# A change to a kernel

A Trainium2 kernel in Tile. Each change is traced through the code before it is run; then its result is given, and at the end why.

## The inputs

From the reference program:

~~~python
D_MODEL = 1024
BATCH = 1
SEQ = 1024
DEPTH = 2
GRID_W = 64
CTX_LEN = 256
N_FOURIER_GROUPS = 4
FOURIER_GROUP_DIM = D_MODEL // 8
FOURIER_WIDTH = N_FOURIER_GROUPS * FOURIER_GROUP_DIM
N_SGU_HEADS = 4
SGU_HEAD_DIM = D_MODEL // 8
SGU_WIDTH = N_SGU_HEADS * SGU_HEAD_DIM
CHUNK = 128
EVEN_IN_WIDTH = FOURIER_WIDTH + 2 * SGU_WIDTH
EVEN_OUT_WIDTH = FOURIER_WIDTH + SGU_WIDTH
NA_HEADS = 16
NA_HEAD_DIM = D_MODEL // NA_HEADS
WIN_H = 8
WIN_W = 16
D_FF = 2816
CONV_W = 3
N_MOD = 6
EPS = 1e-6
NEG_INF = -1e30
N_EVEN = (DEPTH + 1) // 2
N_ODD = DEPTH // 2
kernel_name = "hybrid_fourier_sgu_natten_dit"
_drawn_inputs = setup_inputs
def setup_inputs(seed: int = 0) -> dict:
    key = jax.random.key(seed)
    ks = jax.random.split(key, 24)
    nrm = jax.random.normal
    D = D_MODEL
    return {
        "x": nrm(ks[0], (BATCH, SEQ, D), jnp.float32),
        "c": nrm(ks[1], (BATCH, D), jnp.float32),
        "ctx": nrm(ks[2], (BATCH, CTX_LEN, D), jnp.float32),
        "c_ctx": nrm(ks[3], (D,), jnp.float32),
        "norm1_g": 1.0 + 0.1 * nrm(ks[4], (DEPTH, D), jnp.float32),
        "norm2_g": 1.0 + 0.1 * nrm(ks[5], (DEPTH, D), jnp.float32),
        "ada_w": 0.5 * D ** -0.5 * nrm(ks[6], (DEPTH, D, N_MOD * D), jnp.float32),
        "ada_b": 0.02 * nrm(ks[7], (DEPTH, N_MOD * D), jnp.float32),
        "even_w_in": D ** -0.5 * nrm(ks[8], (N_EVEN, D, EVEN_IN_WIDTH), jnp.float32),
        "even_w_s": CHUNK ** -0.5 * nrm(ks[9], (N_EVEN, N_SGU_HEADS, CHUNK, CHUNK), jnp.float32),
        "even_b_s": 1.0 + 0.1 * nrm(ks[10], (N_EVEN, N_SGU_HEADS, CHUNK), jnp.float32),
        "even_w_out": EVEN_OUT_WIDTH ** -0.5 * nrm(ks[11], (N_EVEN, EVEN_OUT_WIDTH, D), jnp.float32),
        "odd_w_qkv": D ** -0.5 * nrm(ks[12], (N_ODD, D, 3 * D), jnp.float32),
        "odd_q_g": 1.0 + 0.1 * nrm(ks[13], (N_ODD, NA_HEAD_DIM), jnp.float32),
        "odd_k_g": 1.0 + 0.1 * nrm(ks[14], (N_ODD, NA_HEAD_DIM), jnp.float32),
        "odd_rpb": 0.1 * nrm(ks[15], (N_ODD, NA_HEADS, 2 * WIN_H - 1, 2 * WIN_W - 1), jnp.float32),
        "odd_w_o": D ** -0.5 * nrm(ks[16], (N_ODD, D, D), jnp.float32),
        "ffn_w_up": D ** -0.5 * nrm(ks[17], (DEPTH, D, 2 * D_FF), jnp.float32),
        "ffn_conv_w": CONV_W ** -0.5 * nrm(ks[18], (DEPTH, CONV_W, D_FF), jnp.float32),
        "ffn_conv_b": 0.02 * nrm(ks[19], (DEPTH, D_FF), jnp.float32),
        "ffn_w_down": D_FF ** -0.5 * nrm(ks[20], (DEPTH, D_FF, D), jnp.float32),
    }
def setup_inputs(seed=0):
    import zlib
    import numpy as np
    out = dict(_drawn_inputs(seed))
    spreads = {}
    factors = {'ctx': 2.769,
     'even_b_s': 3.456,
     'odd_q_g': 8.0,
     'odd_k_g': 8.0,
     'odd_rpb': 29.066,
     'ffn_conv_b': 8.0}
    for name, (base, spread) in spreads.items():
        noise = np.random.default_rng([zlib.crc32(name.encode()), seed]).standard_normal(out[name].shape)
        drawn = base * np.exp(spread * noise) if base else spread * noise
        out[name] = __import__('jax').numpy.asarray(drawn.astype(out[name].dtype))
    for name, factor in factors.items():
        out[name] = (out[name] * factor).astype(out[name].dtype)
    return out
~~~

## The kernel

This version passes the check below. Parts that the changes do not touch are left out, as marked.

~~~python
import math
from contextlib import ExitStack
import concourse.bass as bass
import concourse.tile as tile
from concourse import mybir
from concourse.masks import make_identity
from concourse._compat import with_exitstack
F32 = mybir.dt.float32
F32R = mybir.dt.float32r
AF = mybir.ActivationFunctionType
ALU = mybir.AluOpType
PSUM = bass.MemoryType.PSUM
P = 128
D = 1024
KD = D // P
NL = 1024
NCX = 256
NMOD = 6
DFF = 2816
NF = DFF // P
# ... lines 21 to 25 left out
ROWS = 16
CB = 8
PASSES = ((0, 0), (0, 1), (1, 0))
def f32(ap):
    return ap.bitcast(F32)
class Half:
    def __init__(self, n, step, fresh, span, live, kept):
        self.n, self.step, self.fresh, self.span, self.live, self.kept = n, step, fresh, span, live, kept
HALVES = ((Half(256, 256, [(0, 0, 512, 0)], [(0, 0, 512, 0)], [(0, 0, 510, 0)], (508,)),
           Half(258, 258, [(0, 512, 512, 4)], [(0, 508, 516, 0)], [(0, 510, 514, 2)], (0,))),
          (Half(320, 324, [(0, 0, 512, 0), (1, 0, 128, 512)], [(0, 0, 512, 0), (1, 0, 128, 512)],
                [(0, 0, 510, 0), (1, 0, 126, 512)], (508, 636)),
           Half(324, 324, [(0, 512, 512, 4), (1, 128, 128, 520)], [(0, 508, 516, 0), (1, 124, 132, 516)],
                [(0, 510, 514, 2), (1, 126, 130, 518)], (0, 516))))
WIDTH = (4 * 258, 4 * 324)
# ... lines 41 to 47 stand in the diff
        return self.acc[:, NL:NL + NCX] if b == 2 else self.acc[:, b * 512:(b + 1) * 512]
    def add(self, k, b, x):
        self.n += 1
        self.lasts[b] = self.tmp[self.n % 2][:, :x.shape[1]]
        self.net.sq_add(k, self.cols(b), x, self.lasts[b])
    def get(self, b):
        return self.cols(b), self.lasts[b]
class Ffn:
# ... lines 56 to 70 stand in the diff
        self.w2 = net.width // 2
        self.acts, self.wds, self.raw, self.slots, self.hf = {}, {}, {}, {}, {}
# ... lines 73 to 83 stand in the diff
        lo = i // 14 * h.step
        return self.slabs[i % 14][:, lo:lo + h.n]
    def first_weights(self):
# ... lines 87 to 93 stand in the diff
        for j, a in enumerate(self.hfa):
            self.hf[j], self.hf[j + 4] = a[:, 0], a[:, 1]
        self.hf[3] = self.t([P, self.w2], "g", bufs=1)
        self.hf[7] = self.t([P, 8 * P], "wq", bufs=3)[:, :self.w2]
        for names in (("A00", "S2"), ("S1", "S4")):
            t = self.net.t(self.net.wpool, [P, 2, KD, P], "wh", F32R, bufs=2)
            for i, x in enumerate(names):
                self.slots[x] = t[:, :, 4 * i:4 * i + 4]
    def scaled(self, s, i, k, o, r):
        nc, net = self.nc, self.net
        st, lo, n, c = self.halves[s].fresh[i]
        sh, gs = net.mod[:, self.layer, st, 3, :], net.gs[:, self.layer, 1, st, :]
        nc.vector.scalar_tensor_tensor(o, self.xs[st][k][:, lo:lo + n], gs[:, k:k + 1], r, ALU.mult, ALU.mult)
        nc.scalar.activation(o, o, AF.Identity, bias=sh[:, k:k + 1])
    def first_norm(self, i):
        st, lo, n, c = self.halves[0].fresh[i]
        for k in range(KD):
# ... lines 111 to 169 stand in the diff
        op = nc.gpsimd.tensor_tensor
        raw = {}
        def load(i):
            t = net.t(net.wpool, [P, KD, P], "wr", bufs=2)
            lo = i * DFF + f * P
            nc.sync.dma_start(t, up[:, lo:lo + P].rearrange("(k p) n -> p k n", p=P))
            raw[f"A{i}0"], raw[f"A{i}1"] = t[:, 0:4], t[:, 4:8]
# ... lines 177 to 185 stand in the diff
                raw["S3"], raw["S2"] = raw["A10"], x
# ... lines 187 to 193 stand in the diff
        raw = self.t([P, 2, 512], "wrd")
        f, lo = j // 2 * 2, j % 2 * 512
# ... lines 196 to 214 stand in the diff
            self.soon = self.up_weights(1, self.slots)
            self.soon["load0"]()
# ... lines 217 to 352 stand in the diff
        self.uid = 0
    def nm(self, s):
        self.uid += 1
        return f"{s}_{self.uid}"
    def t(self, pool, shape, tag, dtype=F32, bufs=None):
        if bufs is None:
            bufs = self.psbufs.get(tag)
        kw = {} if bufs is None else {"bufs": bufs}
        return pool.tile(shape, dtype, tag=tag, name=self.nm(tag), **kw)
    def split(self, h, l, src, e=None):
        self.nc.scalar.activation(h, src, AF.Copy)
        return (e or self.nc.vector).tensor_tensor(l, src, f32(h), ALU.subtract)
    def raw_weights(self, src, tag="wr"):
        raw = self.t(self.wpool, [P, KD, P], tag, bufs=2)
        self.nc.sync.dma_start(raw, src.rearrange("(k p) n -> p k n", p=P))
        return raw
    def weights(self, src, raw=None, e=None):
        raw = self.raw_weights(src) if raw is None else raw
# ... lines 371 to 373 left out
    def proj(self, items, srcs, order=range(KD), by_block=False, hooks=None, apart=False):
        nc = self.nc
        order = list(order)
        hooks = hooks or {}
        if by_block:
            for i, s in enumerate(srcs):
                some = [(w, outs[i:i + 1]) for w, outs in items if len(outs) > i]
# ... lines 381 to 392 left out
    def mm3(self, out, l, r, first=True, last=True):
# ... lines 394 to 428 left out
        self.mod = self.t(cp, [P, 2, 2, NMOD, KD], "mod")
        self.gs = self.t(cp, [P, 2, 2, 2, KD], "gs")
        def early():
            c = k1()
            nc.scalar.activation(self.sT[:, :, 0], c[:, 0:8], AF.Silu)
            nc.scalar.activation(self.sT[:, :, 1], c[:, 8:16], AF.Silu)
            self.n1g, self.n2g, self.convb = c[:, 16:32], c[:, 32:48], c[:, 48:92]
            self.adab = k2()
# ... lines 437 to 455 left out
        acc = self.t(self.ps, [P, 512], "pq")
# ... lines 457 to 472 left out
        bias = self.adab[:, layer * 48 + j * 8:layer * 48 + j * 8 + 8].rearrange("p (q b) -> p q b", b=2)
# ... lines 474 to 487 left out
        acc = room()
# ... lines 489 to 523 left out
    def sq_add(self, k, acc, x, tmp):
        nc = self.nc
        nc.scalar.activation(acc if k == 0 else tmp, x, AF.Square)
        if 0 < k < KD - 1:
            nc.gpsimd.tensor_tensor(acc, acc, tmp, ALU.add)
    def presum(self, acc):
        pre = self.t(self.cpool, [P, 8], "pre", bufs=3)[:, :acc.shape[1] // P]
        self.nc.vector.tensor_copy(pre, self.colsum(acc))
        return pre
    def rstd_col(self, pre, last):
        nc = self.nc
        n = last.shape[1] // P
        col = self.t(self.cpool, [P, 8], "rcol", bufs=3)[:, :n]
        nc.vector.tensor_tensor(col, self.colsum(last), pre, ALU.add)
        nc.scalar.activation(col, col, AF.Sqrt, bias=self.eps)
        nc.vector.reciprocal(col, col)
        return col
    def roots(self, x):
        self.nc.scalar.activation(self.junk, x, AF.Sqrt, bias=self.eps, scale=0.0)
    def spread_to(self, out, col):
        for i in range(0, col.shape[1], 4):
            n = min(4, col.shape[1] - i)
# ... lines 546 to 552 stand in the diff
            for e, w, outs in mats:
                self.proj([(w, [outs[b]])], [srcs[b]], order, hooks=queue.pop(0) if queue else None)
                with self.tc.high_priority():
                    update(e, b, outs[b])
                    square(e, b)
            def sums(b=b):
                with self.tc.high_priority():
                    a, last = acc(b)
                    cols[b] = self.rstd_col(self.presum(a), last)
            def rest(b=b):
                with self.tc.high_priority():
# ... lines 564 to 575 stand in the diff
    def norm_block(self, xs, r, hs, layer, n, s, scratch):
        nc = self.nc
        sh = self.mod[:, layer, s, 0 if n == 0 else 3, :]
        gs = self.gs[:, layer, n, s, :]
        w = r.shape[1]
        ts = {}
        def scaled(k):
            ts[k] = scratch()[:, :w]
            nc.vector.scalar_tensor_tensor(ts[k], xs[k], gs[:, k:k + 1], r, ALU.mult, ALU.mult)
        ahead = 1
        for k in range(KD + ahead):
            if k < KD:
                scaled(k)
                nc.scalar.activation(hs[k][0], ts[k], AF.Identity, bias=sh[:, k:k + 1])
            if k >= ahead:
                j = k - ahead
                nc.vector.scalar_tensor_tensor(hs[j][1], ts[j], sh[:, j:j + 1], f32(hs[j][0]), ALU.add, ALU.subtract)
    def blocks(self, xl, xc, h):
        res = []
        for st, x, lo, n, c, ho in ((0, xl, 0, 512, 0, self.lat), (0, xl, 512, 512, 512, self.lat + 512),
                                    (1, xc, 0, NCX, NL, 0)):
            if x is not None:
                res.append((slice(c, c + n), st, [t[:, lo:lo + n] for t in x],
                            h and [[p[:, ho:ho + n] for p in hk] for hk in h]))
        return res
    def operand(self, i):
        tag, bufs = ("hs", 14) if i < 7 else ("hx", 2)
# ... lines 603 to 607 left out
    def srcs(self, h, ctx):
        cols = [slice(self.lat + lo, self.lat + lo + 512) for lo in (0, 512)] + [slice(0, NCX)] * ctx
        return [lambda k, p, c=c: h[k][p][:, c] for c in cols]
    def even(self, h, ada, spill, ws, hooks, close):
# ... lines 612 to 615 left out
        def go(*cols, ws=None, hooks=None, fill=0):
            hooks = hooks or {}
# ... lines 618 to 634 left out
        first = go(8, 9, ws=ws, hooks=hooks)
        with self.tc.issue_after(self.loaded.ins):
            raw = self.raw_weights(w_in[:, 10 * P:11 * P])
        ws = [self.weights(None, raw)]
# ... lines 639 to 718 left out
        ws = [self.weights(w_in[:, g * P:(g + 1) * P]) for g in range(2)]
# ... lines 720 to 783 left out
        for (f, L, ps, tb, ar, ac, mid, _), es, e in zip(streams, eo, em):
# ... lines 785 to 800 left out
        for (f, L, ps, tb, ar, ac, _, end), st, ms in zip(streams, sts, mss):
# ... lines 802 to 825 left out
        sp = self.t(pool, [P, 2, n], f"hsp{n}", F32R, bufs=1)
# ... lines 827 to 839 left out
    def cols(self, ap):
        return ap.rearrange("p (r cb c) -> p cb r c", cb=CB, c=8)
# ... lines 842 to 894 left out
        todo = []
# ... lines 896 to 945 left out
        self.bias = {}
# ... lines 947 to 959 left out
        raw = self.t(self.att0, [P, ROWS, 3, 8], "braw")
# ... lines 961 to 974 left out
        for lo, n, k0, m in ((896, 2, 1, mr), (0, 3, 0, mi), (640, 2, 0, mr)):
# ... lines 976 to 978 left out
    def attention(self, pool, first, xl):
        nc = self.nc
        self.att1 = pool
        tiles, st, ph, sums = {0: first}, {}, {}, {}
        oo, of, todo, wide, scaled, done, first_scores = [], [], [], [], [], [], []
# ... lines 984 to 1037 left out
        def high(hd, cb):
            tl, v = st[hd, cb]
            nc.scalar.activation(v[:, 0], tl, AF.Copy)
        def low(hd, cb):
            tl, v = st.pop((hd, cb))
            nc.vector.tensor_tensor(v[:, 1], tl, f32(v[:, 0]), ALU.subtract)
# ... lines 1044 to 1099 left out
        def scale(steady=False):
# ... lines 1101 to 1109 left out
        def split(steady=False):
            pr, j = done.pop()
            o, h, l = (chunk(t[:, 0:NL], j) for t in (of[pr], oo[pr][0], oo[pr][1]))
            if steady:
                nc.gpsimd.tensor_copy(h, o)
            else:
                nc.scalar.activation(h, o, AF.Copy)
            nc.gpsimd.tensor_tensor(l, o, f32(h), ALU.subtract)
        order = (('S0', 0), ('w1', 3), ('H0', 1), ('L1', 4), ('R0', 0), ('F0', 2), ('T1', 1), ('E0', 1), ('F1', 2), ('A1', 4), ('T0', 0), ('c0', 2), ('S1', 0), ('X1', 2), ('V1', 3), ('M0', 0), ('w0', 2), ('c1', 2), ('E1', 1), ('Y1', 2))
# ... lines 1119 to 1122 left out
        engines = mybir.EngineType
        proj = []
        sums[0] = self.t(pool, [P, CB, 2], "sums", bufs=2)
# ... lines 1126 to 1133 left out
        with self.tc.manual_schedule(engines={engines.PE, engines.DVE, engines.Activation}):
            for i in range(n + max(lag for _, lag in order)):
# ... lines 1136 to 1153 left out
                if i == n - 12:
                    raw = self.raw_weights(self.a["odd_w_o"][0][:, 0:P], "wh")
# ... lines 1156 to 1163 left out
            while done or todo or wide:
                if done:
                    split()
                    continue
                if not wide:
                    widen()
                spread(self.t(self.ps, [P, NL], "st"))
                scale()
                split()
            project(KD - 1)
            nc.vector.scalar_tensor_tensor(xl[0], proj[1], self.mod[:, 1, 0, 2, 0:1], xl[0], ALU.mult, ALU.add)
        return oo
    def run(self, out):
        nc, tc, a = self.nc, self.tc, self.a
        dr = tc.dram_tile
        xd = dr([KD, P, NL + NCX], F32, name="xd")
# ... lines 1180 to 1186 stand in the diff
        self.psbufs = {"ps": 2, "pq": 4}
        self.cpool = self.ctx.enter_context(pool(name="cpool", bufs=1))
        self.wpool = self.ctx.enter_context(pool(name="wpool", bufs=2))
        with tc.using_default_side("right"):
            self.xpool = self.ctx.enter_context(pool(name="xpool", bufs=8))
# ... lines 1192 to 1195 left out
        self.hpool = cstack.enter_context(pool(name="hpool0", bufs=1))
        self.width, self.lat = WIDTH[1], NCX
# ... lines 1198 to 1202 left out
        with pool(name="psa", bufs=2, space=PSUM) as self.ps:
            xl, xc = [self.xl() for _ in range(KD)], [self.xc() for _ in range(KD)]
            sstack = ExitStack()
            sp = sstack.enter_context(pool(name="start", bufs=1))
            early, late = self.setup(mp)
# ... lines 1208 to 1214 left out
            acc = self.t(sp, [P, T], "acc")
            h = [self.operand(i) for i in range(KD)]
            blks = self.blocks(xl, xc, h)
            def turn(i, k):
                n = len(xn[i])
                pt = self.t(self.ps, [P, 512], "pq")
                for j in range(n):
                    nc.tensor.transpose(pt[:, j * P:(j + 1) * P], xn[i][j][:, k * P:(k + 1) * P], self.ident)
                if i == 0:
                    nc.vector.tensor_copy(blks[i][2][k], pt[:, :n * P])
                else:
                    nc.scalar.activation(blks[i][2][k], pt[:, :n * P], AF.Copy)
# ... lines 1227 to 1238 left out
            def room():
                return self.t(mp, [P, 512], "adaw", bufs=6)
# ... lines 1241 to 1297 left out
            xl, xc, items = [], [], []
            fstack = ExitStack()
            hooks = {1: lambda: next(work), 4: lambda: (next(work), operand(3, f[3]))}
            for d in range(KD):
                x1, x2 = self.xl(), self.xc()
# ... lines 1303 to 1313 left out
                def update(e, i, out):
                    c, st, xs, _ = blks[i]
                    nc.vector.scalar_tensor_tensor(xs[e], out, self.mod[:, 0, st, 2, e:e + 1], xs[e],
                                                   ALU.mult, ALU.add)
                if d == KD - 1:
# ... lines 1319 to 1323 left out
                    hooks = self.finish(items, self.srcs(y, True), order, update, ffn, sq.get,
                                        lambda e, i: sq.add(e, i, blks[i][2][e]))
                    break
                self.proj([it[1:] for it in items], self.srcs(y, True), order=order, hooks=hooks)
                if d == 0:
                    fp = fstack.enter_context(pool(name="ffn0", bufs=1))
                    more = rest(chunks[6:], lambda: self.t(fp, [P, D], "wd", bufs=4))
                    hooks = {i: lambda: next(more, None) for i in range(KD)}
                    ffn = Ffn(self, 0, (xl, xc), [t for k in order[:7] for t in y[k]], fp)
                    sq = ffn.sq
                for e, w, outs in items:
                    for i in range(3):
                        update(e, i, outs[i])
                        sq.add(e, i, blks[i][2][e])
                items = []
        self.psbufs = {"pq": 8}
        with pool(name="psb", bufs=2, space=PSUM) as self.ps:
            h = [[ffn.slabs[2 * k + q] for q in range(2)] for k in range(KD - 1)]
            wide, cols = [], []
# ... lines 1343 to 1351 stand in the diff
                cols.append(self.rstd_col(self.presum(acc), tmp))
            def early():
                h.append(self.operand(KD - 1))
                r = self.t(fp, [P, 4, P], "ws", bufs=1).rearrange("p k n -> p (k n)")
                self.spread_to(r, cols[0])
                yield
                with tc.issue_after(ffn.tail.ins):
# ... lines 1359 to 1365 stand in the diff
                o, c = room(d, b), 0
                for x, t0, n in late[0][b]:
                    nc.scalar.activation(o[:, c:c + n], x[d][:, t0:t0 + n], AF.Square)
                    c += n
                if 0 < d < KD - 1:
                    nc.gpsimd.tensor_tensor(room(0, b), room(0, b), o, ALU.add)
            def room(d, b):
                n = 384 + 128 * b
                if d == 0 or (d == KD - 1 and b == 0):
                    lo = 384 * b if d == 0 else 896
                    return wide[0][:, lo:lo + n]
                return wide[1][:, d % 2 * 648:d % 2 * 648 + n]
            def sums(b):
                cols.append(self.rstd_col(self.presum(room(0, b)), room(KD - 1, b)))
            def norm(b):
                self.spread_to(room(0, b), cols[b + 1])
                for x, st, t0, n, c in late[1][b]:
# ... lines 1383 to 1396 left out
            first = []
# ... lines 1398 to 1404 left out
        self.hpool = self.ctx.enter_context(pool(name="hpool1", bufs=1))
        self.width, self.lat = WIDTH[0], 0
# ... lines 1407 to 1410 left out
        with pool(name="psd", bufs=2, space=PSUM, reuse_waits="tile") as self.ps, pool(name="ffn1", bufs=1) as fp:
            ffn = Ffn(self, 1, (xl,), [t for k in range(KD - 1) for t in o[k]], fp)
            sq = ffn.sq
            blks = self.blocks(xl, None, None)
            def update(e, i, out):
                xs = blks[i][2]
                nc.vector.scalar_tensor_tensor(xs[e], out, self.mod[:, 1, 0, 2, e:e + 1], xs[e], ALU.mult, ALU.add)
# ... lines 1418 to 1453 left out
            def early():
                for d in range(KD):
                    emit(d, 0, 384)
                    yield
            def done(d, b):
                if d > 0:
                    emit(d - 1, *((384, 256), (640, 384))[b])
                if d == KD - 1:
                    emit(d, *((384, 256), (640, 384))[b])
# ... lines 1463 to 1511 left out
    outs = []
# ... lines 1513 to 1519 left out
~~~

## The check

Each version is built for the chip and then run in the instruction-level simulator with its race detector on. The run must end, and the outputs must be finite and agree with the reference within bounds. A version can fail by a data race, a semaphore race, a deadlock, NaN or inf, wrong values, a read of memory that it has not written, or a refusal by the build. The simulator fills memory that was never written with NaN and refuses most reads of bytes that still belong to an earlier tile. Tile gives a tile its slot at its first write; tiles of one tag take their slots in the order in which the code first writes them, while other ready work may be reordered; a deadlock over slots is found when the kernel is built. The race detector takes semaphore waits and drains, with what follows from them, as order. Queue order serves between TensorE's matmuls and transposes, except in the row-tile case below; on another engine it does not order a compute instruction's write after an earlier compute instruction's read, whatever the distance. It also counts as data races, when nothing orders them, two engines on one PSUM bank and 32-partition quadrant, reads included; two matmuls from different row tiles of one tiling mode into one bank and quadrant; and two Pool instructions in which different Q7 cores both read or both write the same 16 partitions, the cores being counted from each operand's start partition. A wait on an engine's compute instruction covers its earlier compute instructions. Most reads of SBUF or PSUM bytes last written under another tensor's name are refused, padding included.

## Change 1, to the kernel above

~~~diff
--- before.py
+++ after.py
@@ -41,7 +41,7 @@
 class Squares:
     def __init__(self, net, pool):
         self.net, self.lasts, self.n = net, {}, 0
-        self.acc = f32(net.t(pool, [P, 2, net.width // 2], "act", F32R, bufs=4)).rearrange("p a b -> p (a b)")
+        self.acc = net.t(pool, [P, net.width], "sq", bufs=1)
         t = net.t(pool, [P, D], "wrd")
         self.tmp = t[:, 0:512], t[:, 512:1024]
     def cols(self, b):
@@ -56,15 +56,19 @@
     OPS = ("B00", "B10", "B11", "T1", "T2", "T3", "N4")
     PROD = dict(P1=("A00", "B00"), P2=("A01", "B10"), P3=("S4", "B11"), P4=("A11", "N4"), P5=("S1", "T1"),
                 P6=("S2", "T2"), P7=("S3", "T3"))
-    ORDER = ("P1", "P2", "P6", "P5", "P7", "P4", "P3")
-    FEED = dict(P2=("A00",), P6=("A01",), P5=("S2",), P7=("S1", "load0"), P4=("S3", "A11", "load1"), P3=("S4", "s"))
-    AFTER = dict(P5=1, P4=1, P3=2)
-    AFTER2 = dict(P4=1, P3=3)
-    ORDER0 = ("P1", "P2", "P3", "P5", "P6", "P7", "P4")
-    FEED0 = dict(P1=("A00",), P2=("A01",), P5=("S1",), P6=("S2", "load0"), P7=("S3",), P4=("A11", "load1", "S4", "s"))
-    FEED1 = dict(P6=("A00", "A01"), P5=("S2",), P7=("S1", "load0"), P4=("S3", "A11", "load1"), P3=("S4", "s"))
-    BESIDE = {1: (1, 3, 6), 2: (1, 2, 4, 5, 6), 3: (1, 2, 4, 5, 6)}
-    POOL = ("A00", "A01", "A11")
+    STEADY = ("P1", "X2-", "prep", "P2", "c00", "silu-", "mul-", "hA00", "P6", "acth-", "c00+", "actl-", "P5", "U", "hA01",
+              "lA00", "X3-", "P7", "hS1", "lS1", "D0", "V", "c11+", "lA01", "P4", "hS2", "hS3", "X0", "lS2", "D1", "c10",
+              "lS3", "load0", "hA11", "P3", "lA11", "load1", "X1", "N", "D2", "hS4", "c01+", "gate", "lS4", "taps", "D3", "s")
+    START = ("P1", "first", "hA00", "lA00", "oT1", "P2", "c00", "hA01", "lA01", "c00+", "P3", "oT2", "sums", "P1+", "oT3",
+             "hS1", "lS1", "c00++", "P2+", "c00p+", "P5", "oN4", "hS2", "lS2", "prep", "P6", "U", "load0", "c01+", "P7", "V",
+             "c11+", "hS3", "lS3", "c01p5", "P4", "c10", "hA11", "lA11", "gate", "load1", "hS4", "taps", "lS4", "s")
+    SECOND = ("P6", "silu-", "hA00", "U", "mul-", "P5", "acth-", "hA01", "lA00", "actl-", "P7", "hS1", "lS1", "V", "c11+",
+              "lA01", "prep", "P4", "hS2", "hS3", "lS2", "c10", "lS3", "load0", "hA11", "P3", "lA11", "load1", "hS4",
+              "c01+", "gate", "lS4", "taps", "s")
+    FREED = dict(P1="B00", P2="B10", P6="T2", P5="T1", P7="T3", P4="N4", P3="B11")
+    TURN = ("O0", "oB10", "silu-", "mul-", "w0", "O1", "acth-", "actl-", "w1", "oT2", "M04", "M05", "M14", "Y4", "M06",
+            "M15", "Y5", "oT1", "M07", "M16", "Y6", "M17", "D0", "Y7", "oT3", "X0", "D1", "D2", "X1", "oN4", "D3")
+    KEPT = ("B00", "B10", "B11", "T3", "T1", "N4", "T2")
     def __init__(self, net, layer, xs, slabs, pool):
         self.net, self.nc, self.layer, self.xs, self.slabs, self.pool = net, net.nc, layer, xs, slabs, pool
         self.halves = HALVES[len(xs) - 1]
@@ -73,11 +77,12 @@
         self.halo = net.t(pool, [P, KD, 2, 4], "halo")
         self.nd = net.nd[len(xs) - 1]
         self.hfa = [f32(self.act()) for _ in range(3)]
+        self.rx = self.t([P, P], "rx", bufs=1) if len(xs) > 1 else None
         self.sq = Squares(net, pool)
     def t(self, shape, tag, dtype=F32, bufs=None):
         return self.net.t(self.pool, shape, tag, dtype, bufs)
     def act(self):
-        return self.t([P, 2, self.w2], "act", F32R, 4)
+        return self.t([P, 2, self.w2], "act", F32R, 3)
     def part(self, s, op, k, q):
         i = (self.OPS.index(op) * 4 + k) * 2 + q
         h = self.halves[s]
@@ -87,7 +92,7 @@
         first = {x: self.t([P, 2, 4, P], "wd", F32R, 4) for x in ("A00", "S1", "S4", "S2")}
         for x in ("A01", "S3"):
             first[x] = self.slots[x] = self.t([P, 2, 4, P], "wq", F32R, 3)
-        self.first, self.busy = (self.up_weights(0, first), first), False
+        self.first = self.up_weights(0, first), first
         for x in ("load0", "load1", "s", "A00", "S2", "S1", "S4", "A01", "S3"):
             self.first[0][x]()
     def begin(self):
@@ -111,59 +116,79 @@
             self.scaled(0, i, k, self.hf[k][:, c:c + n], self.sq.cols(2 * i)[:, 0:n])
     def ahead(self):
         nc, net = self.nc, self.net
-        free = self.sq.cols(0)
-        for i, (a, b) in enumerate(zip(self.halves[0].kept, self.halves[1].kept)):
-            nc.sync.dma_start(self.nd[:, :, b:b + 4].rearrange("k p n -> p k n"), self.halo[:, :, i])
-        for i, (st, lo, n, c) in enumerate(self.halves[1].fresh):
-            r = self.sq.cols(i + 1)
-            if i == 0:
-                net.spread_to(r, self.cols[1])
-            else:
-                r = r[:, n:2 * n]
-            for k in range(KD):
-                m = k % (512 // n) * n
-                self.scaled(1, i, k, free[:, m:m + n], r)
-                nc.sync.dma_start(self.nd[k, :, c:c + n], free[:, m:m + n])
-                if i == 0 or k % 2:
-                    yield
-    def operands(self, s):
-        nc, net = self.nc, self.net
-        h = self.halves[s]
+        h = self.halves[1]
+        acc = self.sq.acc
+        m = h.n // 2 if len(self.xs) > 1 else h.n
+        if len(self.xs) > 1:
+            tmp, r = acc[:, 0:4 * m], [acc[:, 4 * m:4 * m + 512], self.rx]
+            net.spread_to(self.rx, self.cols[2][:, 1:2])
+        else:
+            tmp, r = self.t([P, 4 * m], "next", bufs=1), [acc[:, 512:1024]]
+        net.spread_to(r[0], self.cols[1])
+        b01, b00, b10, b11 = tmp = [tmp[:, i * m:(i + 1) * m] for i in range(4)]
+        yield
+        for j in range(4):
+            for q in range(h.n // m):
+                for k, x in ((j, (b00, b01)), (j + 4, (b10, b11))):
+                    for i in range(2):
+                        lo = i * h.n + q * m
+                        for c, t in zip(h.kept, range(2)):
+                            a, b = max(lo, c), min(lo + m, c + 4)
+                            if a < b:
+                                nc.scalar.activation(x[i][:, a - lo:b - lo], self.halo[:, k, t, a - c:b - c], AF.Copy)
+                        for t, (st, t0, n, c) in enumerate(h.fresh):
+                            a, b = max(lo, c), min(lo + m, c + n)
+                            if a < b:
+                                o = x[i][:, a - lo:b - lo]
+                                sh, gs = net.mod[:, self.layer, st, 3, :], net.gs[:, self.layer, 1, st, :]
+                                nc.vector.scalar_tensor_tensor(o, self.xs[st][k][:, t0 + a - c:t0 + b - c], gs[:, k:k + 1],
+                                                               r[t][:, a - c:b - c], ALU.mult, ALU.mult)
+                                nc.scalar.activation(o, o, AF.Identity, bias=sh[:, k:k + 1])
+                to = self.nd[:, j, :, q * m:(q + 1) * m]
+                for i, x in enumerate((b00, b10, b11)):
+                    nc.sync.dma_start(to[i], x)
+                yield
+                for o, x, y in ((b00, b01, b00), (b01, b11, b01), (b11, b11, b00), (b10, b10, b11)):
+                    nc.vector.tensor_tensor(o, x, y, ALU.subtract)
+                for i, x in enumerate(tmp):
+                    nc.sync.dma_start(to[3 + i], x)
+                yield
+    def bring(self, op):
+        for j in range(4):
+            x = self.part(1, op, j, 1)
+            self.nc.sync.dma_start(f32(x), self.nd[self.KEPT.index(op), j, :, :self.halves[1].n])
+    def parted(self, op):
+        for j in range(4):
+            hi, lo = self.part(1, op, j, 0), self.part(1, op, j, 1)
+            self.net.split(hi, lo, f32(lo))
+    def operands(self):
+        nc = self.nc
+        h = self.halves[0]
         n = h.n
-        later = []
+        self.late = {}
+        x = {j: (self.hf[j][:, :n], self.hf[j][:, n:2 * n], self.hf[j + 4][:, :n], self.hf[j + 4][:, n:2 * n]) for j in range(4)}
         def split(op, j, x):
-            net.split(self.part(s, op, j, 0), self.part(s, op, j, 1), x, nc.gpsimd if s == 1 and op in ("N4", "T3", "T2") else None)
-        def sub(o, x, y):
-            nc.gpsimd.tensor_tensor(o, x, y, ALU.subtract)
+            self.net.split(self.part(0, op, j, 0), self.part(0, op, j, 1), x)
         for j in range(4):
-            if s == 1:
-                a = net.t(net.hpool, [P, net.width], "hx", bufs=2)
-                self.hf[j], self.hf[j + 4] = a[:, :self.w2], a[:, self.w2:]
-                nc.sync.dma_start(a.rearrange("p (q n) -> p q n", q=2),
-                                  self.nd.rearrange("(q j) p n -> j p q n", j=4)[j])
-            else:
-                for k in (j, j + 4):
-                    for i, c in enumerate(h.kept):
-                        nc.gpsimd.tensor_copy(self.halo[:, k, i], self.hf[k][:, c:c + 4])
-            x0, x1 = self.hf[j], self.hf[j + 4]
-            b00, b01, b10, b11 = x0[:, :n], x0[:, n:2 * n], x1[:, :n], x1[:, n:2 * n]
-            split("B00", j, b00)
-            split("B10", j, b10)
-            split("B11", j, b11)
-            sub(b00, b01, b00)
-            sub(b01, b11, b01)
-            sub(b11, b11, b00)
-            sub(b10, b10, b11)
-            late = (("T1", b00), ("T2", b11), ("T3", b01), ("N4", b10))
-            if s == 0:
-                later += [(op, j, x) for op, x in late if op != "T1" or j > 1]
-                late = late[:j < 2]
-            for op, x in late:
-                split(op, j, x)
-            yield
-        for op, j, x in sorted(later, key=lambda i: self.OPS.index(i[0])):
-            split(op, j, x)
-        yield
+            for i, c in enumerate(h.kept):
+                if j < 3:
+                    nc.scalar.activation(self.halo[:, j::4, i], self.hfa[j][:, :, c:c + 4], AF.Copy)
+                else:
+                    for k in (j, j + 4):
+                        nc.scalar.activation(self.halo[:, k, i], self.hf[k][:, c:c + 4], AF.Copy)
+            split("B00", j, x[j][0])
+        for op, i in (("B10", 2), ("B11", 3)):
+            for j in range(4):
+                split(op, j, x[j][i])
+        for j in range(4):
+            b00, b01, b10, b11 = x[j]
+            for o, a, b in ((b00, b01, b00), (b01, b11, b01), (b11, b11, b00), (b10, b10, b11)):
+                nc.vector.tensor_tensor(o, a, b, ALU.subtract)
+            for op, o in (("T1", b00), ("T2", b11), ("T3", b01), ("N4", b10)):
+                if op == "T1" and j < 2:
+                    split(op, j, o)
+                else:
+                    self.late.setdefault(op, []).append(lambda op=op, j=j, o=o: split(op, j, o))
     def up_weights(self, f, slots):
         nc, net = self.nc, self.net
         up = net.a["ffn_w_up"][self.layer]
@@ -177,9 +202,11 @@
         def rows():
             raw["S1"] = self.t([P, 4, P], "ws", bufs=1)
             op(raw["S1"], raw["A10"], raw["A11"], ALU.add)
-        def split(name):
+        def high(name):
+            nc.scalar.activation(slots[name][:, 0], raw[name], AF.Copy)
+        def low(name):
             x = raw[name]
-            net.split(slots[name][:, 0], slots[name][:, 1], x, nc.gpsimd if self.busy and name in self.POOL else None)
+            nc.vector.tensor_tensor(slots[name][:, 1], x, f32(slots[name][:, 0]), ALU.subtract)
             if name == "A00":
                 op(raw["A10"], x, raw["A10"], ALU.subtract)
                 op(x, raw["S1"], x, ALU.subtract)
@@ -187,7 +214,9 @@
             if name == "S1":
                 op(x, raw["A01"], raw["S2"], ALU.subtract)
                 raw["S4"] = x
-        steps = {x: lambda x=x: split(x) for x in ("A00", "S2", "S1", "S4", "A01", "S3", "A11")}
+        steps = {}
+        for x in ("A00", "S2", "S1", "S4", "A01", "S3", "A11"):
+            steps.update({"h" + x: lambda x=x: high(x), "l" + x: lambda x=x: low(x), x: lambda x=x: (high(x), low(x))})
         steps.update(load0=lambda: load(0), load1=lambda: load(1), s=rows)
         return steps
     def fetch(self, j):
@@ -196,19 +225,24 @@
         self.nc.sync.dma_start(raw, self.net.a["ffn_w_down"][self.layer][f * P:(f + 2) * P, lo:lo + 512]
                                .rearrange("(t p) n -> p t n", p=P))
         self.raw[j] = raw
-    def down_weights(self, j):
-        raw = self.raw.pop(j)
-        self.wds[j] = []
-        for i in range(2):
+    def down_weights(self, j, some=(0, 1)):
+        raw = self.raw[j]
+        if some[0] == 0:
+            self.wds[j] = []
+        for i in some:
             wd = self.t([P, 2, 4, P], "wd", F32R, 4)
             self.net.split(wd[:, 0], wd[:, 1], raw[:, i].rearrange("p (d n) -> p d n", n=P))
             self.wds[j].append(wd)
-    def up(self, s, f, hooks, downs, prep, beside):
+    def prep(self, j):
+        if j > 0:
+            self.down_weights(j - 1)
+        if j < NF:
+            self.fetch(j)
+    def up(self, s, f, norm):
         nc, net = self.nc, self.net
         h = self.halves[s]
         n = h.n
         g0 = s * NF + f
-        self.busy = len(downs) > 0
         if g0 == 0:
             now, w = self.first
             self.slots["A11"] = self.t([P, 2, 4, P], "wq", F32R, 3)
@@ -217,136 +251,178 @@
         else:
             w = self.slots
         soon = self.soon if g0 + 1 < 2 * NF else {}
-        steps = dict(soon) if g0 + 1 < 2 * NF else {}
+        ops = dict(soon)
         for x in ("load0", "load1", "s"):
-            steps.pop(x, None)
+            ops.pop(x, None)
         if g0 + 2 < 2 * NF:
             self.soon = self.up_weights((f + 2) % NF, self.slots)
-            steps.update((x, self.soon[x]) for x in ("load0", "load1", "s"))
-        gv = net.t(net.hpool, [P, net.width], "hx", bufs=2)
-        C0, C1 = gv[:, :2 * n], gv[:, self.w2:self.w2 + 2 * n]
-        c00, c01, c10, c11 = C0[:, :n], C0[:, n:], C1[:, :n], C1[:, n:]
+            ops.update((x, self.soon[x]) for x in ("load0", "load1", "s"))
         cw, layer = net.convw[self.layer], self.layer
-        g = self.t([P, self.w2], "g", bufs=1)[:, :2 * n]
+        x = {}
+        def room():
+            gv = net.t(net.hpool, [P, net.width], "hx", bufs=2)
+            C0, C1 = gv[:, :2 * n], gv[:, self.w2:self.w2 + 2 * n]
+            x.update(C0=C0, C1=C1, c00=C0[:, :n], c01=C0[:, n:], c10=C1[:, :n], c11=C1[:, n:])
         def product(p):
+            if p == "P1":
+                room()
             wn, bn = self.PROD[p]
-            o = net.t(net.ps, [P, 512], "pq" if p in ("P2", "P5") else "pq")[:, :n]
+            onto = self.ONTO.get(p) if g0 or p != "P3" else None
+            o = net.t(net.ps, [P, 512], "pq")[:, :n] if onto is None else x[onto]
             for k in range(4):
                 for i, (wp, sp) in enumerate(PASSES):
-                    nc.tensor.matmul(o, w[wn][:, wp, k], self.part(s, bn, k, sp), start=(k == 0 and i == 0),
-                                     stop=(k == 3 and i == 2))
-            return o
-        def add(o, x, y):
-            nc.vector.tensor_tensor(o, x, y, ALU.add)
+                    nc.tensor.matmul(o, w[wn][:, wp, k], self.part(s, bn, k, sp),
+                                     start=(onto is None and k == 0 and i == 0), stop=(k == 3 and i == 2),
+                                     skip_group_check=onto is not None)
+            x[p] = o
+        def first():
+            w["A11"] = self.t([P, 2, 4, P], "wd", F32R, 4)
+            for st in (now["A11"], soon["load1"], soon["s"]):
+                st()
+        def add(o, a, b):
+            return lambda: nc.vector.tensor_tensor(x[o], x[a], x[b], ALU.add)
+        def copy(o, a):
+            return lambda: nc.scalar.activation(x[o], x[a], AF.Copy)
         def gate():
-            w0, w1, w2 = (cw[:, j * NF + f:j * NF + f + 1] for j in range(3))
-            nc.scalar.activation(g, C0, AF.Identity, bias=net.convb[:, layer * NF + f:layer * NF + f + 1], scale=w1)
+            x["g"] = self.t([P, self.w2], "g", bufs=1)[:, :2 * n]
+            nc.scalar.activation(x["g"], x["C0"], AF.Identity, bias=net.convb[:, layer * NF + f:layer * NF + f + 1],
+                                 scale=cw[:, NF + f:NF + f + 1])
+        def taps():
+            g, C0 = x["g"], x["C0"]
+            w0, _, w2 = (cw[:, j * NF + f:j * NF + f + 1] for j in range(3))
             for _, _, m, c in h.span:
                 nc.vector.scalar_tensor_tensor(g[:, c + 1:c + m], C0[:, c:c + m - 1], w0, g[:, c + 1:c + m],
                                                ALU.mult, ALU.add)
                 nc.vector.scalar_tensor_tensor(g[:, c:c + m - 1], C0[:, c + 1:c + m], w2, g[:, c:c + m - 1],
                                                ALU.mult, ALU.add)
-            nc.scalar.activation(g, g, AF.Silu)
-        x = {}
-        todo = [("P1", lambda: nc.scalar.activation(c00, x["P1"], AF.Copy)),
-                ("P1 P6", lambda: add(c10, x["P6"], c00)),
-                ("P6 P2", lambda: add(c00, c00, x["P2"])),
-                ("P6 P5", lambda: add(c01, x["P5"], c10)),
-                ("P6 P5 P7", lambda: add(c10, c10, x["P7"])),
-                ("P6 P5 P7", lambda: add(c11, c10, x["P5"])),
-                ("P6 P5 P7 P4", lambda: add(c10, c10, x["P4"])),
-                ("P6 P5 P3", lambda: add(c01, c01, x["P3"])),
-                ("P6 P5 P3 P2", gate)]
-        order, feed = (self.ORDER if f else self.ORDER0, self.FEED if f >= 2 - s else (self.FEED0, self.FEED1)[f])
-        cut = 3 - f if f < 2 and s == 0 else 7
-        for i, p in enumerate(order):
-            if i == cut:
-                yield
-            x[p] = product(p)
-            if g0 == i == 0:
-                w["A11"] = self.t([P, 2, 4, P], "wd", F32R, 4)
-                for st in (now["A11"], soon["load1"], soon["s"]):
-                    st()
-            if i in hooks:
-                hooks[i]()
-            if i == 2:
-                prep()
-            if i in beside:
-                beside[i]()
-            for it in [it for it in todo if set(it[0].split()) <= set(x)]:
-                todo.remove(it)
-                with net.tc.high_priority():
-                    it[1]()
-            m = (self.AFTER if f != 2 else self.AFTER2).get(p, 0)
-            for fn in downs[:m]:
-                fn()
-            downs = downs[m:]
-            for st in feed.get(p, ()):
-                if st in steps:
-                    steps[st]()
-        act = self.acts[f] = self.act()
-        with net.tc.high_priority():
-            nc.vector.tensor_tensor(g, g, C1, ALU.mult)
-            self.tail = net.split(act[:, 0, :2 * h.n], act[:, 1, :2 * h.n], g)
+        def high():
+            self.acts[f] = self.act()
+            nc.scalar.activation(self.acts[f][:, 0, :2 * h.n], x["g"], AF.Copy)
+        def low():
+            a = self.acts[f]
+            self.tail = nc.vector.tensor_tensor(a[:, 1, :2 * h.n], x["g"], f32(a[:, 0, :2 * h.n]), ALU.subtract)
+        def down(d):
+            x["X%d" % d] = self.down(s, f - 2, f % 2 * 4 + d, None, True)
+        ops.update({p: lambda p=p: product(p) for p in self.PROD})
+        ops.update({"c00": copy("c00", "P1"), "c00+": add("c00", "c00", "P2"), "U": copy("c01", "P6"),
+                    "V": copy("c10", "P7"), "c11+": add("c11", "c10", "P5"), "c10": copy("c10", "P4"),
+                    "c01+": add("c01", "c01", "P3"), "c01p5": add("c01", "c01", "P5"), "gate": gate, "taps": taps,
+                    "silu": lambda: nc.scalar.activation(x["g"], x["g"], AF.Silu),
+                    "mul": lambda: nc.vector.tensor_tensor(x["g"], x["g"], x["C1"], ALU.mult), "acth": high, "actl": low,
+                    "prep": lambda: self.prep(f), "first": first, "N": lambda: next(norm, None)})
+        if 2 <= f < NF - 1:
+            for d in range(4):
+                ops["D%d" % d] = lambda d=d: down(d)
+                ops["X%d" % d] = lambda d=d: x["X%d" % d]()
+        return ops
+    ONTO = dict(P6="P1", P7="P6", P4="P7", P3="P5")
     def blocks(self, s):
         n = self.halves[s].n
         return [(0, 2 * n)] if 2 * n <= 512 else [(0, n), (n, n)]
-    def down(self, s, j, d, blocks=None):
+    def take(self, s, d, out):
         nc, net = self.nc, self.net
-        fs = j // 2 * 2, j // 2 * 2 + 1
-        h = self.halves[s]
-        for lo, m in blocks or self.blocks(s):
-            pd = net.t(net.ps, [P, 512], "pq")[:, :m]
-            for i, f in enumerate(fs):
-                for pi, (wp, sp) in enumerate(PASSES):
-                    nc.tensor.matmul(pd, self.wds[j][i][:, wp, d % 4], self.acts[f][:, sp, lo:lo + m],
-                                     start=(i == 0 and pi == 0), stop=(i == len(fs) - 1 and pi == 2))
-            for st, t0, num, c in h.live:
+        for lo, m, pd in out:
+            for st, t0, num, c in self.halves[s].live:
                 a, b = max(lo, c), min(lo + m, c + num)
                 if a < b:
                     x = self.xs[st][d][:, t0 + a - c:t0 + b - c]
                     nc.vector.scalar_tensor_tensor(x, pd[:, a - lo:b - lo], net.mod[:, self.layer, st, 5, d:d + 1], x,
                                                    ALU.mult, ALU.add)
+    def down_part(self, j, i, d, out, first, last):
+        f = j // 2 * 2 + i
+        for lo, m, pd in out:
+            for pi, (wp, sp) in enumerate(PASSES):
+                self.nc.tensor.matmul(pd, self.wds[j][i][:, wp, d % 4], self.acts[f][:, sp, lo:lo + m],
+                                      start=(first and pi == 0), stop=(last and pi == 2))
+    def outs(self, s, blocks=None):
+        return [(lo, m, self.net.t(self.net.ps, [P, 512], "pq")[:, :m]) for lo, m in blocks or self.blocks(s)]
+    def down(self, s, j, d, blocks=None, later=False):
+        out = []
+        for blk in blocks or self.blocks(s):
+            o = self.outs(s, [blk])
+            for i in range(2):
+                self.down_part(j, i, d, o, i == 0, i == 1)
+            out += o
+        if later:
+            return lambda: self.take(s, d, out)
+        self.take(s, d, out)
+    def turn(self):
+        open_, ops = {}, {}
+        def begin(i):
+            for d in range(4, KD):
+                if i == 0:
+                    open_[d] = self.outs(0)
+                self.down_part(NF - 3, i, d, open_[d], i == 0, False)
+        def last(d):
+            ops["X%d" % d] = self.down(0, NF - 2, d, None, True)
+        for i in range(2):
+            ops["O%d" % i] = lambda i=i: begin(i)
+            ops["w%d" % i] = lambda i=i: self.down_weights(NF - 1, (i,))
+            for d in range(4, KD):
+                ops["M%d%d" % (i, d)] = lambda i=i, d=d: self.down_part(NF - 1, i, d, open_[d], False, i == 1)
+        for d in range(4, KD):
+            ops["Y%d" % d] = lambda d=d: self.take(0, d, open_[d])
+        for d in range(4):
+            ops["D%d" % d] = lambda d=d: last(d)
+        ops.update(("o" + op, lambda op=op: self.parted(op)) for op in self.OPS)
+        return ops
     def run(self, hooks, beside, early, done):
-        def prep(j):
-            if j > 0:
-                with self.net.tc.high_priority():
-                    self.down_weights(j - 1)
-            if j < NF:
-                self.fetch(j)
-        for s, norm in ((0, self.ahead()), (1, beside)):
-            if s == 1:
-                next(beside, None)
-            ups = []
-            for f in range(NF):
-                ups.append(self.up(s, f, hooks, [lambda d=d, j=f - 2: self.down(s, j, j % 2 * 4 + d) for d in range(4)]
-                                   if 2 <= f < NF - 1 else [], lambda f=f: prep(f),
-                                   {i: lambda: next(norm, None) for i in self.BESIDE.get(f, ())}))
-                hooks = {}
-                if f < 2 and s == 0:
-                    next(ups[f])
-                if f or s:
-                    for one in ups:
-                        for _ in one:
-                            pass
-                    ups = []
-            side = self.operands(1) if s == 0 else early()
-            for d in range(4, KD):
-                self.down(s, NF - 3, d)
-                next(side, None)
-            prep(NF)
-            for b, block in enumerate(self.blocks(s) if s else [None]):
-                for d in range(KD):
-                    self.down(s, NF - 2 + d // 4, d, block and [block])
-                    if s:
-                        if d == 0:
-                            for _ in side:
-                                pass
-                        done(d, b)
-                    elif d % 3 == 0:
-                        next(side, None)
-            for _ in side:
-                pass
+        engines = mybir.EngineType
+        old = {}
+        def emit(toks, ops):
+            for x in toks:
+                if x[-1] == "-":
+                    if x[:-1] in old:
+                        old[x[:-1]]()
+                elif x in ops:
+                    ops[x]()
+        with self.net.tc.manual_schedule(engines={engines.PE, engines.DVE, engines.Activation, engines.Pool}):
+            for s, norm in ((0, self.ahead()), (1, beside)):
+                for f in range(NF):
+                    none = iter(())
+                    if s == 0 and f == 0:
+                        ops, nxt = self.up(0, 0, none), None
+                        for k, fns in self.late.items():
+                            ops["o" + k] = lambda fns=fns: [fn() for fn in fns]
+                        ops["sums"] = hooks[1]
+                        for x in self.START:
+                            if x in ("P1+", "c00++", "P2+", "c00p+"):
+                                nxt = nxt or self.up(0, 1, none)
+                                nxt[{"P1+": "P1", "c00++": "c00", "P2+": "P2", "c00p+": "c00+"}[x]]()
+                            else:
+                                ops[x]()
+                        old = ops
+                        continue
+                    ops = nxt if s == 0 and f == 1 else self.up(s, f, norm if s or f > 2 else none)
+                    toks = self.SECOND if s == 0 and f == 1 else self.STEADY
+                    if s == 0 and f == NF - 1:
+                        ops = dict(ops)
+                        for p, op in self.FREED.items():
+                            ops[p] = lambda fn=ops[p], op=op: (fn(), self.bring(op))
+                        ops["D0"] = lambda: self.parted("B00")
+                    if s == 1 and f == 0:
+                        ops["X0"] = lambda: self.parted("B11")
+                    emit(toks, ops)
+                    old = ops
+                if s == 0:
+                    ops = self.turn()
+                    emit(self.TURN, ops)
+                    old = ops
+        with self.net.tc.high_priority():
+            for x in ("silu", "mul", "acth", "actl"):
+                old[x]()
+        side = early()
+        for d in range(4, KD):
+            self.down(1, NF - 3, d)
+            next(side, None)
+        self.prep(NF)
+        for b, block in enumerate(self.blocks(1)):
+            for d in range(KD):
+                self.down(1, NF - 2 + d // 4, d, [block])
+                if d == 0:
+                    for _ in side:
+                        pass
+                done(d, b)
 class Net:
     def __init__(self, ctx, tc, a):
         self.ctx, self.tc, self.nc, self.a = ctx, tc, tc.nc, a
@@ -546,7 +622,7 @@
             pm = self.spread(col[:, i:i + n], n)
             self.nc.scalar.activation(out[:, i * P:i * P + pm.shape[1]], pm, AF.Copy)
     def finish(self, mats, srcs, order, update, ffn, acc, square):
-        queue, cols, left = [], {}, []
+        queue, cols = [], {}
         self.roots(acc(0)[0][:, 0:1])
         seq = (0, 2, 1) if len(srcs) == 3 else (0, 1)
         for b in seq:
@@ -564,12 +640,8 @@
                     self.spread_to(acc(b)[0], cols[b])
                 ffn.first_norm(b // 2)
                 if b == seq[-2]:
-                    left.append(ffn.operands(0))
-                    for _ in range(4):
-                        next(left[0])
+                    ffn.operands()
             if b == seq[-1]:
-                for _ in left[0]:
-                    pass
                 ffn.cols = cols
                 return {1: sums}
             queue = [{2: sums, 5: rest}] if b == seq[-2] else [{5: sums}, {5: rest}]
@@ -1180,7 +1252,7 @@
         self.kd = dr([NPAIR, 2, P, NL + NCX], F32, name="kd")
         self.vd = dr([HEADS, P, 20 * HD], F32, name="vd")
         self.qd = dr([NPAIR, 2, P, NL], F32, name="qd")
-        self.nd = [dr([KD, P, w // 2], F32, name=f"nd{i}") for i, w in enumerate(WIDTH)]
+        self.nd = [dr([7, 4, P, w // 4], F32, name=f"nd{i}") for i, w in enumerate(WIDTH)]
         self.bd = dr([HEADS, ROWS, 8, 384], F32, name="bd")
         T = NL + NCX
         pool = tc.tile_pool
@@ -1343,9 +1415,10 @@
             def scratch():
                 return self.t(fp, [P, 8 * P], "wq", bufs=3)
             def beside():
-                e = f32(ffn.act()).rearrange("p a b -> p (a b)")
+                e = ffn.t([P, self.width], "sq", bufs=1)
                 acc, tmp = e[:, 0:512], e[:, 512:1024]
-                yield
+                for _ in range(2):
+                    yield
                 for k in range(KD):
                     self.sq_add(k, acc, xl[k][:, 0:512], tmp)
                     yield
@@ -1359,7 +1432,7 @@
                     self.norm_block([x[:, 0:508] for x in xl], r[:, 0:508],
                                     [[p[:, NCX:NCX + 508] for p in hk] for hk in h], 1, 0, 0, scratch)
                 yield
-                wide.extend(f32(ffn.act()).rearrange("p a b -> p (a b)") for _ in range(2))
+                wide.extend((ffn.t([P, self.width], "sq", bufs=1), f32(ffn.act()).rearrange("p a b -> p (a b)")))
             late = ([((xl, 448, 384),), ((xl, 768, 256), (xc, 0, NCX))],
                     [((xl, 0, 508, 324, 60),), ((xl, 0, 832, 192, 64), (xc, 1, 0, NCX, 256))])
             def done(d, b):
~~~

### Trace

1. Hunks in order.
- `Squares.acc`: moves from tag "act" (bufs 4) to a new tag "sq", `[P, width]` fp32, bufs 1.
- Schedule tables: `ORDER`/`FEED` are replaced by token lists `STEADY`, `START`, `SECOND`, `TURN`, plus `FREED` and `KEPT`.
- `Ffn.__init__`: new `rx` `[P,P]` for layer 0; "act" bufs go from 4 to 3.
- `first_weights`: `busy` is dropped.
- `ahead`, `bring`, `parted`, `operands`: second-half operands are formed in `acc` or "next", stored to `nd`, then reloaded into the low slabs. Halo copies move to ScalarE.
- `up_weights`: each split becomes separate h and l steps.
- `down_weights` gains `some`; `up` returns ops, with PSUM chaining by `ONTO`; `turn` is new; the two-half loop of `run` sits under `manual_schedule` for PE, DVE, ACT and Pool.
- `finish`: `operands()` is called once.
- `nd` becomes `[7,4,P,w//4]`.
- `beside` and `wide[0]` move to "sq"; one extra yield.

2. Do the chained sums match the old algebra? Old: c00=P1+P2, c01=P1+P6+P5+P3, c11=P1+P6+P7+P5, c10=P1+P6+P7+P4.
- STEADY: bank A holds P1; `c00` copies it before P6 lands on A; `c00+` adds P2.
- `U` copies A=P1+P6 to c01 before P7. `V` copies P1+P6+P7 to c10. `c11+` adds bank B=P5, before P3 lands on B.
- P4 lands on A, and `c10` copies the full sum. P3 lands on B, and `c01+` adds P5+P3. All four match.
- START (g0=0): P3 has its own tile; `c01+` and `c01p5` add P3 and P5 separately. This matches too.
- SECOND reuses `nxt`, whose P1, c00, P2 and c00+ ran in START. `U` and `V` come in the right places.

3. Do the written-bits survive? The Trainium skill, "PSUM — Partial Sum Buffer", states that `first_mm` clears bits only in its own bank, that `last_mm` changes nothing, and that a synchronised mid-group read is allowed. Each "pq" tile is one bank, so no other `start=True` touches A. The chained matmuls write the same n columns on 128 partitions and accumulate. Reads and later writes hit one tile, so Tile orders them.

4. PSUM slots in TURN, `"pq": 8`, half 0. The source of `psbufs` for "psd" is left out.
- Layer 0: 2n=640, so two blocks per d. O0 opens 4×2=8 tiles. All readers of f=21 (the last are `c10` and `c01+`) are issued earlier, and f=21 has no X ops.
- D0 comes after Y4–Y6 (six freed) and takes 2. Y7 frees 2. X0 frees D0's two; D1 and D2 take 4; X1 frees 2; D3 takes 2.
- X2 and X3 run as `X2-`/`X3-` in s=1, f=0 through `old`. There P1 and P2 raise the count to 4+1, X2 frees 2, and it stays under 8.
- STEADY with s=1, f≥2: A, P2, B plus at most three pending downs (D1, D2, D3 at 2 each, X1 before D2). At D3: A and B are released, D2 and D3 hold 4. At D1: A, B, D0 until X0. The peak fits.

5. "act" with bufs 3. Before the loop, `hfa` takes all three slots. `acts[0]` is first written at `acth-` in SECOND, after `oN4`, the last reader of `hfa`, in START.
- At step f, `acth-` writes acts[f-1].
- Odd f: the downs use j=f-2, pair (f-3, f-2), so three are live.
- Even f: pair (f-2, f-1); the new tile takes the slot of f-4, last read at D3 of step f-1.
- TURN: acts[21] takes the slot of 18, read by O0, which is issued earlier. acts[19] is read by O1.
- s=1, f=0: `silu-` finds nothing in the turn ops. acts[0] comes at f=1, after D3 of TURN.
- Tail: `wide[1]` takes the slot of 19. It is first written in `done`, after `down(1, NF-3, d)`. No cycle.

6. "wd" with bufs 4. `prep(f)` writes wds[f-1] (2 tiles) while wds[f-2] is live. wds[f-3] was last read at D3 of the previous step, issued earlier.
- TURN: wds[19] and wds[20] fill four slots. `w0` follows O0 (frees wds[19][0]); `w1` follows O1.
- `raw[21]` is no longer popped, so `w1` finds it.
- START: five "wd" tiles (A00, S1, S4, S2, A11). A11 needs A00's slot, freed after P1. `prep` at f=0 only fetches. SECOND's `prep` comes after START's P7/P4.

7. Weight slots overwritten in step order. STEADY: hA00 after P1, hA01 after P2, hS1 after P5, hS2 after P6, hS3 after P7, hA11 after P4, hS4 after P3. Each follows its reader.
- Raw chain: lA00 forms S3 and S2; lS1 forms S4 from raw A01 and S2; load0 follows lS3; `s` follows load1 and lS4.
- In SECOND, P1 and P2 ran in START. START's hA00 writes `self.slots` for f=1 while f=0 reads `first`. `hA01` follows P2 on the shared tile. `P1+` builds `nxt` after `first` has run `soon["s"]`. `P2+` precedes SECOND's hA01.

8. `ahead`: 1 + 4·q·2 yields, which is 17 for layer 0 (m=162) and 9 for layer 1 (m=258). N fires at f=3..21, 19 times, enough for both.
- Sizes: tmp 648 + 512 = 1160 ≤ 1296.
- `acc[:,0:648]` overlays old columns. `first_norm` is done with them, and `cols[1]` was summed at "sums". Layer 1 uses `acc[:,512:1024]` as before.
- Coverage, layer 0: halo 0–4, fresh 4–516, halo 516–520, fresh 520–648, so all 648 columns are written. Layer 1: 4+512=516.
- `rx` uses `cols[2][:,1:2]`, context tokens 128–255, matching the old `r[:, n:2n]`.
- Does it read x already updated? Half-0 downs touch tokens 0–510 and context 0–126, which are disjoint from the fresh ranges.
- Stores: b01,b00,b10,b11 after the subtractions hold T3,T1,N4,T2, which is `KEPT[3:]`. The subtractions wait on the earlier DMAs through Tile's tracking.

9. `bring`/`parted`. At f=21 each bring follows the last product on that operand, and the last N data exists by f=19 (17th call).
- For layer 0 ops with index ≥14 use a step of 324, so the regions of different operands do not overlap across halves.
- Splits: B00 at D0 of f=21; B10, T2, T1, T3, N4 in TURN; B11 at X0 of s=1, f=0, before P3.
- `f32(x)` as DMA destination avoids a cast on HWDGE. The in-place low write has identical in and out patterns.
- Whether the builder accepts an fp32 write into an F32R slab is not shown.

10. "sq" with bufs 1: `acc` is last read by `ahead` in s=0, and `e` is written at the third N of s=1. N now fires once per f, 22 times: 2 empty + 8 squares, then the sums. `wide[0]` follows `e`'s last read.

11. "hx" bufs 2: START holds gv0 and gv1; f=2's room takes gv0's slot, last read at SECOND's `mul-`. In STEADY, `c00` writes the new tile while only the previous one is live. "g": `hf[3]` is freed by `oT3` before `gate`; later gates follow `actl-`.

12. Space: "act" loses 5184 B, "sq" adds 5184 B and `rx` adds 512 B in layer 0. Layer 1 adds "next", 4128 B. The total cannot be formed from the printed lines.

13. Weighing. No certain fault was found. The riskiest new access is the accumulation onto a bank already read (`onto`), closed by `start=(onto is None and ...)` and by the token order in step 2. Next is the full 8-bank opening in TURN, closed by Y4–Y6 preceding D0. The residual risks are a space refusal in layer 1 and a slot deadlock through left-out lines. The forecast is a pass.

Verdict before the run: it passes the check (chance of passing: 66 in 100).

### Result

The version passed the check.

## Why change 1 passed

A near version deadlocked:

~~~text
DeadlockException: Deadlock detected!
Tile wrd_675_4818 (needed by I-4819, InstDMACopy from kernel.py::225) is waiting for a slot of tag 'wrd' of pool 'ffn0' (bufs=1); all of that tag's slots are held by wrd_653_4604.
Tile wr_691_4996 (needed by I-4997, InstDMACopy from kernel.py::200) is waiting for a slot of tag 'wr' of pool 'wpool' (bufs=2); all of that tag's slots are held by wr_669_4782, wr_670_4798.
Tile wd_673_4812 (needed by I-4813, InstActivation from kernel.py::438) is waiting for a slot of tag 'wd' of pool 'ffn0' (bufs=4); all of that tag's slots are held by wd_633_4392, wd_634_4395, wd_651_4598, wd_652_4601.
[cut]
~~~

From that version to this one:

~~~diff
--- before.py
+++ after.py
@@ -57,7 +57,7 @@
     PROD = dict(P1=("A00", "B00"), P2=("A01", "B10"), P3=("S4", "B11"), P4=("A11", "N4"), P5=("S1", "T1"),
                 P6=("S2", "T2"), P7=("S3", "T3"))
-    STEADY = ("P1", "X2-", "P2", "c00", "silu-", "mul-", "hA00", "P6", "acth-", "c00+", "actl-", "P5", "U", "hA01",
+    STEADY = ("P1", "X2-", "prep", "P2", "c00", "silu-", "mul-", "hA00", "P6", "acth-", "c00+", "actl-", "P5", "U", "hA01",
               "lA00", "X3-", "P7", "hS1", "lS1", "D0", "V", "c11+", "lA01", "P4", "hS2", "hS3", "X0", "lS2", "D1", "c10",
-              "lS3", "load0", "hA11", "P3", "lA11", "load1", "X1", "N", "prep", "D2", "hS4", "c01+", "gate", "lS4", "taps", "D3", "s")
+              "lS3", "load0", "hA11", "P3", "lA11", "load1", "X1", "N", "D2", "hS4", "c01+", "gate", "lS4", "taps", "D3", "s")
     START = ("P1", "first", "hA00", "lA00", "oT1", "P2", "c00", "hA01", "lA01", "c00+", "P3", "oT2", "sums", "P1+", "oT3",
              "hS1", "lS1", "c00++", "P2+", "c00p+", "P5", "oN4", "hS2", "lS2", "prep", "P6", "U", "load0", "c01+", "P7", "V",
@@ -228,5 +228,6 @@
     def down_weights(self, j, some=(0, 1)):
         raw = self.raw[j]
-        self.wds.setdefault(j, [])
+        if some[0] == 0:
+            self.wds[j] = []
         for i in some:
             wd = self.t([P, 2, 4, P], "wd", F32R, 4)
~~~

The change could most easily have broken at "wd" (bufs=4). `self.wds` is keyed by j alone, and both halves run j = 0 to 21. `if some[0] == 0: self.wds[j] = []` restarts the list, so `down_part` reads `self.wds[j][i]` from the current half. `wds[f-3]` is then last read at `D3` of step f-1, before `prep(f)` needs its two slots.

The near version's `self.wds.setdefault(j, [])` kept the half-0 tiles at indices 0 and 1, so half 1 read them again. The diff also moves `prep`, but by the code that alone would leave those half-1 reads in place. A slot is released only after the tile's last reader; the holders come from the message, the late readers from the code. Counting `nm` calls gives likely pairings:
- wd_633/634 are `wds[0]` and wd_651/652 are `wds[1]`.
- wd_673 is the first tile of `wds[2]` at f=3, blocked at I-4813.
- wrd_675 waits because wrd_653 feeds that blocked split. The "wr" wait likely follows from the same block.

The pass does not clear one overlap in layer 1, where half 0 steps by 256 and half 1 by 258. At f=21, for one, `bring("B00")` writes columns 0–257 of slabs 1, 3, 5 and 7. P2 and P3, issued later, read columns 256–257 there as half-0 parts 15, 17, 19 and 21. By the code those values are replaced. The size of that error was not isolated (not run), and the simulator pass settles nothing about the chip.

The trace in hindsight. Step 6 decided it: "wds[f-3] was last read at D3 of the previous step" is true, but only through `self.wds[j] = []`, which the trace never named.

Step 4 is false at "P1 and P2 raise the count to 4+1": `X2-` comes before P2, so the count runs 4, 5, 3, 4. Its "At D1: A, B, D0 until X0" is misordered too: in `STEADY`, `X0` comes before `D1`, and never more than two downs are pending, not three.

Step 9 tested overlap for layer 0 only (step 324 in both halves) and missed layer 1's 256 against 258, which overlaps in the passing version.

Steps 4 and 12 rested on left-out lines. The result settles the open doubts on space, slot deadlock and the fp32 write into an F32R slab, for the build and simulator.

To carry over. When a helper that collects pool tiles in a dict is split into several calls and its keys repeat in a later pass, check that the entry is reset, since a stale tile's later reader holds its slot. When one half's operands are loaded while the other half's are still read, compare both halves' offsets in every configuration.
